# A change to a kernel

A Trainium2 kernel in raw Bass. Each change is traced through the code before it is run; then its result is given, and at the end why.

## The inputs

From the reference program:

~~~python
D_MODEL = 2048
BATCH = 1
SEQ = 256
DEPTH = 1
SSM_EXPAND = 2
SSM_D_INNER = SSM_EXPAND * D_MODEL
SSM_HEAD_DIM = 64
SSM_HEADS = SSM_D_INNER // SSM_HEAD_DIM
SSM_GROUPS = 8
SSM_HEADS_PER_GROUP = SSM_HEADS // SSM_GROUPS
SSM_STATE = 128
SSM_CONV = 4
SSM_CHUNK = 256
SSM_CONV_CH = SSM_D_INNER + 2 * SSM_GROUPS * SSM_STATE
ATT_HEAD_DIM = 64
ATT_HEADS = D_MODEL // (2 * ATT_HEAD_DIM)
ATT_QK = 2 * ATT_HEADS * ATT_HEAD_DIM
ATT_V = ATT_HEADS * 2 * ATT_HEAD_DIM
Q_BLOCK = 128
ROPE_THETA = 10000.0
FFN_HIDDEN = (((8 * D_MODEL + 2) // 3 + 255) // 256) * 256
IN_SIZES = (SSM_D_INNER, SSM_CONV_CH, SSM_HEADS, ATT_QK, ATT_QK, ATT_V, D_MODEL, D_MODEL)
IN_TOTAL = sum(IN_SIZES)
NORM_EPS = 1e-6
SUBLN_EPS = 1e-5
kernel_name = "hybrid_gated_ssd_diffattn_swiglu"
_drawn_inputs = setup_inputs
def setup_inputs(seed: int = 0) -> dict:
    key = jax.random.key(seed)
    ks = jax.random.split(key, 24)
    f32 = jnp.float32
    L = DEPTH
    def normal(k, shape, scale):
        return jax.random.normal(k, shape, f32) * scale
    dt0 = jnp.exp(jax.random.uniform(ks[5], (L, SSM_HEADS), f32, math.log(1e-3), math.log(1e-1)))
    return {
        'x': normal(ks[0], (BATCH, SEQ, D_MODEL), 1.0),
        'mix_norm_w': 1.0 + normal(ks[1], (L, D_MODEL), 0.02),
        'w_in': normal(ks[2], (L, D_MODEL, IN_TOTAL), D_MODEL ** -0.5),
        'conv_w': normal(ks[3], (L, SSM_CONV, SSM_CONV_CH), SSM_CONV ** -0.5),
        'conv_b': normal(ks[4], (L, SSM_CONV_CH), 0.02),
        'dt_bias': dt0 + jnp.log(-jnp.expm1(-dt0)),
        'a_log': jnp.log(jax.random.uniform(ks[6], (L, SSM_HEADS), f32, 1.0, 16.0)),
        'd_skip': 1.0 + normal(ks[7], (L, SSM_HEADS), 0.02),
        'ssm_norm_w': 1.0 + normal(ks[8], (L, SSM_D_INNER), 0.02),
        'w_ssm_proj': normal(ks[9], (L, SSM_D_INNER, D_MODEL), SSM_D_INNER ** -0.5),
        'q_norm_w': 1.0 + normal(ks[10], (L, ATT_HEAD_DIM), 0.02),
        'k_norm_w': 1.0 + normal(ks[11], (L, ATT_HEAD_DIM), 0.02),
        'lambda_q1': normal(ks[12], (L, ATT_HEAD_DIM), 0.1),
        'lambda_k1': normal(ks[13], (L, ATT_HEAD_DIM), 0.1),
        'lambda_q2': normal(ks[14], (L, ATT_HEAD_DIM), 0.1),
        'lambda_k2': normal(ks[15], (L, ATT_HEAD_DIM), 0.1),
        'subln_w': 1.0 + normal(ks[16], (L, 2 * ATT_HEAD_DIM), 0.02),
        'w_attn_proj': normal(ks[17], (L, ATT_V, D_MODEL), ATT_V ** -0.5),
        'w_out': normal(ks[18], (L, D_MODEL, D_MODEL), D_MODEL ** -0.5),
        'ffn_norm_w': 1.0 + normal(ks[19], (L, D_MODEL), 0.02),
        'w_ffn_gate': normal(ks[20], (L, D_MODEL, FFN_HIDDEN), D_MODEL ** -0.5),
        'w_ffn_up': normal(ks[21], (L, D_MODEL, FFN_HIDDEN), D_MODEL ** -0.5),
        'w_ffn_down': normal(ks[22], (L, FFN_HIDDEN, D_MODEL), FFN_HIDDEN ** -0.5),
    }
def setup_inputs(seed=0):
    import zlib
    import numpy as np
    out = dict(_drawn_inputs(seed))
    spreads = {}
    factors = {'conv_b': 4.219,
     'd_skip': 8.0,
     'ssm_norm_w': 5.824,
     'q_norm_w': 6.723,
     'k_norm_w': 7.165,
     'lambda_q2': 8.0,
     'subln_w': 7.018,
     'ffn_norm_w': 4.587}
    for name, (base, spread) in spreads.items():
        noise = np.random.default_rng([zlib.crc32(name.encode()), seed]).standard_normal(out[name].shape)
        drawn = base * np.exp(spread * noise) if base else spread * noise
        out[name] = __import__('jax').numpy.asarray(drawn.astype(out[name].dtype))
    for name, factor in factors.items():
        out[name] = (out[name] * factor).astype(out[name].dtype)
    return out
~~~

## The kernel

This version passes the check below. Parts that the changes do not touch are left out, as marked.

~~~python
from contextlib import ExitStack, contextmanager
import concourse.bass as bass
import numpy as np
from concourse import mybir
F32 = mybir.dt.float32
F32R = mybir.dt.float32r
BF16 = mybir.dt.bfloat16
ALU = mybir.AluOpType
ACT = mybir.ActivationFunctionType
AX = mybir.AxisListType.X
P = 128
T = 256
TT = T // P
D = 2048
KD = D // P
DI = 2 * D
KI = DI // P
HS = 64
HP = 64
G = 8
HG = HS // G
NS = 128
TAPS = 4
XBC = DI + 2 * G * NS
STARTED = 1
NA = 16
DH = 64
FF = 5632
KF = FF // P
CW = 512
CT = CW // P
UK = 2
RING = 4
LEAD = 4
UPC = KD // UK
COL_Z = 0
COL_X = DI
COL_BC = COL_X + DI
COL_DT = COL_X + XBC
COL_Q = COL_DT + HS
COL_K = COL_Q + D
COL_V = COL_K + D
COL_GS = COL_V + D
COL_GA = COL_GS + D
NORM_EPS = 1e-6
SUBLN_EPS = 1e-5
LAM_INIT = 0.8 - 0.6 * float(np.exp(-0.3 * 0))
MASKED = -1e30
C_ID, C_TRI, C_MASK_SL, C_MASK_QK, C_ROPE = 0, P, 2 * P, 3 * P, 4 * P
C_ALL = C_ROPE + TT * 2 * DH
R_CONV = 2 * (XBC // P)
R_BIAS, R_MIX, R_FFN, R_SSM, R_SUB = 0, 48, 64, 80, 112
R_ALL = 113
# ... lines 54 to 66 left out
        at = C_ROPE + t * 2 * DH
# ... lines 68 to 70 left out
    def __init__(self):
        self.base, self.n = 0, 0
    def step(self, k=1):
        self.n += k
        return self.base + self.n
    def now(self, k=0):
        return self.base + self.n + k
@contextmanager
def repeat(engine, times, counts):
    before = [t.n for t, _ in counts]
    with engine.Fori(0, times) as i:
        for (t, per), n in zip(counts, before):
            t.base, t.n = i * per + n, 0
        yield i
        for t, per in counts:
            assert t.n == per, (t.n, per)
    for (t, per), n in zip(counts, before):
        t.base, t.n = 0, n + times * per
def layer(nc, x, mix_norm_w, w_in, conv_w, conv_b, dt_bias, a_log, d_skip, ssm_norm_w, w_ssm_proj,
# ... lines 90 to 92 left out
    with ctx:
        base = -(-nc.sbuf_base // 64) * 64
        def at(name, kb, shape, dtype=F32):
            return nc.alloc_sbuf_tensor_at(name, shape, dtype, offset=base + int(kb * 1024))
        def sem(name):
            return ctx.enter_context(nc.semaphore(name))
# ... lines 99 to 124 left out
        bc_raw = at("bc_raw", 135, [P, 2 * G, T])
        bc = at("bc", 119, [P, 2 * G, T])
        merge_a = at("merge_a", 151, [P, KD, T])
        sq = at("sq", 167, [P, TT, CW])
        rot_a = at("rot_a", 171, [P, TT, CW])
        rot_b = at("rot_b", 175, [P, TT, CW])
        rope = at("rope", 179, [P, 2, TT, 2, DH])
        qk_row = at("qk_row", 181, [P, 2, 2, TT, P])
        qkT = at("qkT", 185, [P, 2, T])
        prob = at("prob", 187, [P, 2, 3 * P])
        wts = at("wts", 190, [P, 3 * P])
        wtsT = at("wtsT", 191.5, [P, 3 * P])
        o_row = at("o_row", 193, [P, TT, P])
        o_sq = at("o_sq", 198, [P, TT, P])
        att = at("att", 199, [P, 64])
        rows = at("rows", 200, [P, 3, P])
        bcast = at("bcast", 202, [P, 9, HS])
        x_row = at("x_row", 119, [P, TT, D])
        rope_in = at("rope_in", 205, [P, TT, 2, DH])
        mask_in = at("mask_in", 206, [P, P])
        yT = at("yT", 87, [P, KI, T])
        y_lo = at("y_lo", 87, [P, KI, T], F32R)
        y_hi = at("y_hi", 119, [P, KI, T], F32R)
        wdt = at("wdt", 167, [P, KD, HS])
        wdt_hi = at("wdt_hi", 171, [P, KD, HS], F32R)
        wdt_lo = at("wdt_lo", 175, [P, KD, HS], F32R)
        decay = at("decay", 167, [P, HG, 3 * P])
        acs_b = at("acs_b", 179, [P, 2, HG // 2, T])
        acs_m = at("acs_m", 187, [P, 2, HG // 2, P])
        conv_x = at("conv_x", 191, [P, CT, T])
        y_row = at("y_row", 195, [P, TT, CW])
        xdt = at("xdt", 199, [P, TT, CW])
        z_row = at("z_row", 203, [P, TT, CW])
        bT = at("bT", 147, [P, T])
        cb = at("cb", 148, [P, 3 * P])
        acsT = at("acsT", 149.5, [HS, T])
        soft = at("soft", 167, [P, 6, TT * HS])
        gate_s = at("gate_s", 167, [P, KD, T])
        m_hi = at("m_hi", 151, [P, KD, T], F32R)
        m_lo = at("m_lo", 167, [P, KD, T], F32R)
        m_row = at("m_row", 199, [P, CT, T])
        x2 = at("x2", 183, [P, TT, D])
        a_hi = at("a_hi", 87, [P, KF, T], F32R)
        a_lo = at("a_lo", 131, [P, KF, T], F32R)
        gate_f = at("gate_f", 175, [P, CT, T])
# ... lines 170 to 174 left out
        acs_dram = nc.dram_tensor("acs_scratch", (HS, T), F32, kind="Internal").ap()
        acc = [ctx.enter_context(nc.psum_tensor(f"acc{p}", [P, 2, CW], F32)) for p in range(2)]
        side = ctx.enter_context(nc.psum_tensor("side", [P, 4, CW], F32))
# ... lines 178 to 193 left out
        bc_first, bc_conv, bc_ready = sem("bc_first"), sem("bc_conv"), sem("bc_ready")
# ... lines 195 to 197 left out
        prob_ready, wts_ready, wts_T, wtsT_ready = sem("prob_ready"), sem("wts_ready"), sem("wts_T"), sem("wtsT_ready")
        pv, o_sums, o_rstd, o_ready, o_T = sem("pv"), sem("o_sums"), sem("o_rstd"), sem("o_ready"), sem("o_T")
# ... lines 200 to 202 left out
        dA_ready, acs_sum, acs_ready, acs_out = sem("dA_ready"), sem("acs_sum"), sem("acs_ready"), sem("acs_out")
        acs_in = [sem(f"acs_in{h}") for h in range(2)]
        acs_masked, decay_exp, decay_ready = sem("acs_masked"), sem("decay_exp"), sem("decay_ready")
        bT_ready, cb_sum, cb_ready = sem("bT_ready"), sem("cb_sum"), sem("cb_ready")
# ... lines 207 to 222 left out
        def _(sp):
            unit = Tally()
            def load(source, row_tile, col):
                s = unit.n
                if not (unit.n < RING and isinstance(unit.base, int)):
                    sp.wait_ge(lo_ready, unit.now(1 - RING))
                src = source[0, row_tile * P:(row_tile + UK) * P, bass.ds(col, CW)]
                sp.dma_start(w_raw[:, s % RING], src.rearrange("(k p) n -> p k n", p=P)).then_inc(raw_in[s % RING], 16)
                unit.step()
            def chunk(source, col, units=UPC):
                for u in range(units):
                    load(source, u * UK, col)
# ... lines 235 to 254 left out
            sp.wait_ge(qk_ready, 2 * D // CW)
            sp.dma_start(wdt[:], w_in[0, :, COL_DT:COL_DT + HS].rearrange("(k p) n -> p k n", p=P)).then_inc(wdt_in, 16)
            for n, first in enumerate((COL_BC, COL_GA)):
                with repeat(sp, 2, [(unit, 2 * UPC)]) as i:
                    for c in range(2):
                        for u in range(UPC):
                            if u in (4, 5):
                                a = u - 4
                                head = 8 * n + 2 * c + a
                                sp.wait_ge(qk_T, i * 4 + max(head - 1, 0) + STARTED)
                                src = qk[:, :, bass.ds(i * 4 + head, 1)].rearrange("p w o t d -> p w (o t) d")
                                sp.dma_start(qk_row[:, a], src).then_inc(row_in[a], 16)
# ... lines 267 to 288 left out
            def store(c):
                sp.wait_ge(out_ready, c + 1)
                sp.dma_start(out_v[:, :, c * CW:(c + 1) * CW], out_row[:, c % 2]).then_inc(out_done[c % 2], 16)
# ... lines 292 to 300 left out
        def _(act):
# ... lines 302 to 307 left out
            def link(instruction):
                instruction.then_inc(act_step, 1)
                act.wait_ge(act_step, own.step())
            def split_hi():
                s, r = unit.n, unit.n % RING
                act.wait_ge(raw_in[r], unit.base * (16 // RING) + 16 * (s // RING + 1))
                if not (isinstance(unit.base, int) and s < RING):
                    act.wait_ge(mm_done, unit.now(1 - RING))
                nc.scalar.activation(w_hi[:, r], w_raw[:, r], ACT.Copy).then_inc(hi_ready, 1)
                unit.step()
            def chunk_done():
                act.wait_ge(mm_done, unit.now(-LEAD))
            def sums(p):
                return acc[p][:].rearrange("p b (n t) -> p (b n) t", t=T)
# ... lines 322 to 329 left out
            def h_rounded(b):
                act.wait_ge(side_T, b + 1)
                for k in (2 * b, 2 * b + 1):
                    last = nc.scalar.activation(h_hi[:, k], side[:, b % 4, (k % 2) * T:(k % 2 + 1) * T], ACT.Copy,
                                                scale=cols[:, R_MIX + k:R_MIX + k + 1])
                last.then_inc(side_hi, 1)
            for b in range(LEAD):
                h_rounded(b)
                split_hi()
            def chunk_squares(c, head):
                for u in range(UPC):
                    split_hi()
                    if head and LEAD + u < KD // 2:
                        h_rounded(LEAD + u)
                    if head and u == LEAD:
                        act.wait_ge(bcast_in, 9 * 16)
                        nc.scalar.activation(decay_rate[:], bcast[:, 1], ACT.Exp).then_inc(lam_exps, 1)
                        act.wait_ge(lam_sums, 2)
                        nc.scalar.activation(small[:, 83:85], small[:, 81:83], ACT.Exp).then_inc(lam_exps, 1)
                chunk_done()
                nc.scalar.activation(sq[:], acc[c][:], ACT.Square).then_inc(sq_read, 1)
# ... lines 351 to 361 left out
            def conv_first_taps(source, tile, buf, n):
                return nc.scalar.activation(buf, source, ACT.Identity, bias=cols[:, bass.ds(tile + (R_BIAS + n), 1)],
                                            scale=taps[:, TAPS - 1, bass.ds(tile + n, 1)])
            def qk_transposed(h):
                act.wait_ge(qk_T, h + 1 + STARTED)
                act.wait_ge(scores, h + STARTED)
                nc.scalar.activation(qkT[:].rearrange("p w t -> p (w t)"), side[:, 0, :], ACT.Copy).then_inc(qkT_ready, 1)
            def head_exps(h, b):
                act.wait_ge(max_ready, h + 1)
                act.wait_ge(wts_ready, h + STARTED)
                for q in range(TT):
                    cut = slice(0, P) if q == 0 else slice(P, 3 * P)
                    for m in range(2):
                        n = 32 * b + 2 * q + m
                        last = nc.scalar.activation(prob[:, m, cut], side[:, 1 + m, cut], ACT.Exp, bias=att[:, n:n + 1],
                                                    accum_out=att[:, n + 4:n + 5])
                last.then_inc(prob_ready, 1)
            def weights_transposed(h):
                act.wait_ge(wts_T, h + 1 + STARTED)
                act.wait_ge(pv, h + STARTED)
                nc.scalar.activation(wtsT[:], side[:, 0, 0:3 * P], ACT.Copy).then_inc(wtsT_ready, 1)
            def output_hi(h):
                act.wait_ge(o_T, h + 1 + STARTED)
                nc.scalar.activation(ya_hi[:, bass.ds(h, 1)].rearrange("p o t -> p (o t)"), side[:, 0, 0:T], ACT.Copy,
                                     scale=small[:, 96:97]).then_inc(ya_hi_ready, 1)
            def chunk_with_heads(a):
                for u in range(UPC):
                    split_hi()
                    if u == 0:
                        qk_transposed(a)
                    if u == 1:
                        qk_transposed(a + 1)
                        head_exps(a, 0)
                    if u == 3:
                        weights_transposed(a)
                        head_exps(a + 1, 1)
                    if u == 5:
                        weights_transposed(a + 1)
                    if u >= 6:
                        output_hi(a + (u - 6))
                chunk_done()
            with repeat(act, 2, [(unit, 2 * UPC)]) as i:
                for c in range(2):
                    chunk_with_heads(i * 4 + 2 * c)
                    nc.scalar.activation(bc_raw[:, bass.ds(i * (2 * CT) + c * CT, CT)], sums(c), ACT.Copy).then_inc(acc_free[c], 1)
            act.wait_ge(wdt_in, 16)
            nc.scalar.activation(wdt_hi[:], wdt[:], ACT.Copy).then_inc(wdt_hi_ready, 1)
# ... lines 409 to 413 left out
            nc.scalar.activation(soft[:, 2], soft[:, 1], ACT.Exp).then_inc(dt_exp, 1)
            act.wait_ge(pv, NA + STARTED)
            with repeat(act, 2, [(unit, 2 * UPC)]) as i:
                for c in range(2):
                    for u in range(UPC):
                        split_hi()
                        if u == 0:
                            first = i * (2 * CT) + c * CT
                            for n in range(CT):
                                last = conv_first_taps(bc_raw[:, bass.ds(first + n, 1)], first + DI // P,
                                                       bc[:, bass.ds(first + n, 1)], n)
                            last.then_inc(bc_first, 1)
                        if u == 5:
                            act.wait_ge(bc_conv, i * 2 + (c + 1))
                            ours = bc[:, bass.ds(i * (2 * CT) + c * CT, CT)]
                            nc.scalar.activation(ours, ours, ACT.Silu).then_inc(bc_ready, 1)
            act.wait_ge(acs_sum, 1)
            nc.scalar.activation(neg_acs[:].rearrange("p t h -> p (t h)"), side[:, 1, 0:TT * HS], ACT.Copy, scale=-1.0).then_inc(acs_ready, 1)
            nc.scalar.activation(acsT[:], side[0:HS, 2, 0:T], ACT.Copy).then_inc(acs_ready, 1)
            act.wait_ge(acs_ready, 2)
            def tail_squares(g):
                act.wait_ge(y_gated, g + 1)
                for t in range(TT):
                    last = nc.scalar.activation(z_row[:, t], y_row[:, t], ACT.Square, accum_out=small[:, 4 + t:5 + t])
                last.then_inc(y_squared, 1)
            def x_chunk(g, head):
                for u in range(UPC):
                    split_hi()
                    if u == 4 and not head:
                        tail_squares(g - 1)
                    if u == 6:
                        act.wait_ge(cb_sum, g)
                        nc.scalar.activation(bT[:], bc[:, bass.ds(g, 1)].rearrange("p o t -> p (o t)"), ACT.Copy).then_inc(bT_ready, 1)
                chunk_done()
                for n in range(CT):
                    last = conv_first_taps(sums(0)[:, n], g * CT, conv_x[:, n], n)
                    if n % 2:
                        last.then_inc(conv_first, 1)
            def exps(g, hf):
                act.wait_ge(acs_masked, (g * 2 + hf + 1) * 2)
                if hf == 0:
                    act.wait_ge(y_sum, g)
                for h4 in range(HG // 2):
                    h = hf * (HG // 2) + h4
                    nc.scalar.activation(decay[:, h, 0:T], acs_b[:, hf, h4], ACT.Exp, bias=neg_acs[:, 0, bass.ds(g * HG + h, 1)])
                    last = nc.scalar.activation(decay[:, h, T:T + P], acs_m[:, hf, h4], ACT.Exp,
                                                bias=neg_acs[:, 1, bass.ds(g * HG + h, 1)])
                last.then_inc(decay_exp, 1)
            def z_chunk(g):
                for u in range(UPC):
                    split_hi()
                    if u == 1:
                        act.wait_ge(cb_sum, g + 1)
                        nc.scalar.activation(cb[:], side[:, 0, 0:3 * P], ACT.Copy).then_inc(cb_ready, 1)
                        act.wait_ge(conv_done, g + 1)
                        nc.scalar.activation(conv_x[:], conv_x[:], ACT.Silu).then_inc(xs_ready, 1)
                    if u == 2:
                        exps(g, 0)
# ... lines 472 to 476 left out
                chunk_done()
                nc.scalar.activation(z_row[:], acc[1][:], ACT.Silu).then_inc(z_ready, 1)
                act.wait_ge(z_ready, g + 1)
                nc.scalar.sem_inc(acc_free[1], 1)
# ... lines 481 to 503 left out
            def residual_hi(c):
                act.wait_ge(x2_T, c + 1)
                for n in range(CT):
                    k = c * CT + n
                    last = nc.scalar.activation(x2T_hi[:, k], side[:, 2:4].rearrange("p b (n t) -> p (b n) t", t=T)[:, n],
                                                ACT.Copy, scale=cols[:, R_FFN + k:R_FFN + k + 1])
                last.then_inc(x2_hi_ready, 1)
# ... lines 511 to 515 left out
            def gate_silu(i):
                act.wait_ge(gate_f_scaled, i + 1)
                nc.scalar.activation(gate_f[:], gate_f[:], ACT.Silu).then_inc(gate_f_ready, 1)
            def up_hi(i):
                act.wait_ge(a_ready, i + 1)
                nc.scalar.activation(a_hi[:, bass.ds(i * CT, CT)], up_f[:], ACT.Copy).then_inc(a_hi_ready, 1)
            def ffn_pair(i, head):
                for u in range(UPC):
                    split_hi()
# ... lines 525 to 544 left out
        def _(dve):
            unit, own = Tally(), Tally()
            def link(instruction):
                instruction.then_inc(dve_step, 1)
                dve.wait_ge(dve_step, own.step())
            def split_lo():
                r = unit.n % RING
                dve.wait_ge(hi_ready, unit.now(1))
                nc.vector.tensor_tensor(w_lo[:, r], w_raw[:, r], w_hi[:, r].bitcast(F32), ALU.subtract).then_inc(lo_ready, 1)
                unit.step()
            def chunk_done():
                dve.wait_ge(mm_done, unit.now(-LEAD))
            def sums(p):
                return acc[p][:].rearrange("p b (n t) -> p (b n) t", t=T)
            link(nc.vector.memset(ones[:], 1.0))
            for t in range(TT):
                dve.wait_ge(rstd_ready, t + 1)
                nc.vector.tensor_scalar(x_row[:, t], x_row[:, t], small[:, 2 + t:3 + t], None, ALU.mult).then_inc(x_normed, 1)
            dve.wait_ge(cols_ready, 2)
            def h_remainder(b):
                dve.wait_ge(side_hi, b + 1)
                for k in (2 * b, 2 * b + 1):
                    last = nc.vector.scalar_tensor_tensor(
                        out=h_lo[:, k], in0=side[:, b % 4, (k % 2) * T:(k % 2 + 1) * T], scalar=cols[:, R_MIX + k:R_MIX + k + 1],
                        in1=h_hi[:, k].bitcast(F32), op0=ALU.mult, op1=ALU.subtract)
                last.then_inc(side_lo, 1)
# ... lines 571 to 603 left out
            def per_head(tile):
                return tile.rearrange("p t (h d) -> p t h d", d=DH)
            def qk_chunk(which, i, c, head=False):
                for u in range(UPC):
                    split_lo()
# ... lines 609 to 642 left out
            def conv_other_taps(source, tile, buf, n, back):
                return nc.vector.scalar_tensor_tensor(
                    out=buf[:, back:T], in0=source[:, 0:T - back], scalar=taps[:, TAPS - 1 - back, bass.ds(tile + n, 1)],
                    in1=buf[:, back:T], op0=ALU.mult, op1=ALU.add)
            def row_maxes(h, b):
                dve.wait_ge(scores, h + 1 + STARTED)
                n = 32 * b
                nc.vector.tensor_reduce(out=att[:, n:n + 2], in_=side[:, 1:3, 0:P], op=ALU.max, axis=AX, negate=True)
                nc.vector.tensor_reduce(out=att[:, n + 2:n + 4], in_=side[:, 1:3, P:3 * P], op=ALU.max, axis=AX,
                                        negate=True).then_inc(max_ready, 1)
            def weights(h, b):
                dve.wait_ge(prob_ready, h + 1 + STARTED)
                dve.wait_ge(wts_T, h + STARTED)
                n = 32 * b
                link(nc.vector.reciprocal(att[:, n + 8:n + 12], att[:, n + 4:n + 8]))
                total = att[:, n + 4:n + 8].rearrange("p (q m) -> p q m", m=2)
                inverse = att[:, n + 8:n + 12].rearrange("p (q m) -> p q m", m=2)
                link(nc.vector.scalar_tensor_tensor(out=att[:, n + 12:n + 14], in0=inverse[:, :, 1], scalar=small[:, 80:81],
                                                    in1=total[:, :, 0], op0=ALU.mult, op1=ALU.mult))
                for q in range(TT):
                    cut = slice(0, P) if q == 0 else slice(P, 3 * P)
                    last = nc.vector.scalar_tensor_tensor(out=wts[:, cut], in0=prob[:, 1, cut], scalar=att[:, n + 12 + q:n + 13 + q],
                                                          in1=prob[:, 0, cut], op0=ALU.mult, op1=ALU.add)
                last.then_inc(wts_ready, 1)
            def head_output(h, b):
                dve.wait_ge(pv, h + 1 + STARTED)
                dve.wait_ge(o_T, h + STARTED)
                n = 32 * b
                for q in range(TT):
                    last = nc.vector.tensor_scalar(o_row[:, q], side[:, 3, q * P:(q + 1) * P], att[:, n + 8 + 2 * q:n + 9 + 2 * q],
                                                   None, ALU.mult)
                link(last)
                for q in range(TT):
                    last = nc.vector.tensor_tensor_reduce(out=o_sq[:, q], in0=o_row[:, q], in1=o_row[:, q], scale=1.0, scalar=0.0,
                                                          op0=ALU.mult, op1=ALU.add, accum_out=att[:, n + 14 + q:n + 15 + q])
                last.then_inc(o_sums, 1)
            def head_normed(h, b):
                dve.wait_ge(o_rstd, h + 1)
                for q in range(TT):
                    n = 32 * b + 18 + q
                    last = nc.vector.tensor_scalar(o_row[:, q], o_row[:, q], att[:, n:n + 1], None, ALU.mult)
                last.then_inc(o_ready, 1)
            def output_lo(h):
                dve.wait_ge(ya_hi_ready, h + 1)
                nc.vector.scalar_tensor_tensor(
                    out=ya_lo[:, bass.ds(h, 1)].rearrange("p o t -> p (o t)"), in0=side[:, 0, 0:T], scalar=small[:, 96:97],
                    in1=ya_hi[:, bass.ds(h, 1)].rearrange("p o t -> p (o t)").bitcast(F32),
                    op0=ALU.mult, op1=ALU.subtract).then_inc(ya_lo_ready, 1)
            def chunk_with_heads(a):
                for u in range(UPC):
                    split_lo()
                    if u == 1:
                        row_maxes(a, 0)
                    if u == 2:
                        weights(a, 0)
                    if u == 3:
                        row_maxes(a + 1, 1)
                    if u == 4:
                        weights(a + 1, 1)
                        head_output(a, 0)
                    if u == 5:
                        head_normed(a, 0)
                    if u == 6:
                        output_lo(a)
                        head_output(a + 1, 1)
                        head_normed(a + 1, 1)
                    if u == 7:
                        output_lo(a + 1)
            head_links = 2 * (2 + 1)
            conv_links = 2 * (TAPS - 2)
            with repeat(dve, 2, [(unit, 2 * UPC), (own, 2 * head_links)]) as i:
                for c in range(2):
                    chunk_with_heads(i * 4 + 2 * c)
            dve.wait_ge(wdt_hi_ready, 1)
            nc.vector.tensor_tensor(wdt_lo[:], wdt[:], wdt_hi[:].bitcast(F32), ALU.subtract).then_inc(wdt_ready, 1)
# ... lines 718 to 720 left out
            def steps_of_dt():
                v, mag, u, p, s, s2 = (soft[:, n] for n in range(6))
                by_tile = "p (t h) -> p t h"
                dve.wait_ge(dt_sum, 1)
                link(nc.vector.tensor_tensor(v.rearrange(by_tile, h=HS), side[:, 1, 0:TT * HS].rearrange(by_tile, h=HS),
                                             dt_bias_b[:].unsqueeze(1).broadcast_to([P, TT, HS]), ALU.add))
                nc.vector.scalar_tensor_tensor(out=mag, in0=v, scalar=-1.0, in1=v, op0=ALU.mult, op1=ALU.min).then_inc(dt_u, 1)
                dve.wait_ge(dt_exp, 1)
# ... lines 729 to 743 left out
            with repeat(dve, 2, [(unit, 2 * UPC), (own, 2 * (TAPS - 2))]) as i:
                for c in range(2):
                    for u in range(UPC):
                        split_lo()
                        if 1 <= u < TAPS:
# ... lines 749 to 756 left out
                            else:
                                last.then_inc(bc_conv, 1)
                    chunk_done()
                    gated = merge_a[:, bass.ds(i * (2 * CT) + c * CT, CT)]
                    nc.vector.tensor_tensor(gated, sums(c), gated, ALU.mult).then_inc(acc_free[c], 1)
            def tail_gated(g):
                dve.wait_ge(y_sum, g + 1)
                dve.wait_ge(skip_ready, g + 1)
                nc.vector.tensor_tensor(y_row[:], side[:, 0:2], y_row[:], ALU.add).then_inc(y_added, 1)
                dve.wait_ge(y_added, g + 1)
                dve.wait_ge(z_ready, g + 1)
                nc.vector.tensor_tensor(y_row[:], y_row[:], z_row[:], ALU.mult).then_inc(y_gated, 1)
            def tail_normed(g):
                dve.wait_ge(y_rstd, g + 1)
                for t in range(TT):
                    last = nc.vector.tensor_scalar(y_row[:, t], y_row[:, t], small[:, 8 + t:9 + t], None, ALU.mult)
                last.then_inc(y_ready, 1)
            def tail_transposed(g):
                dve.wait_ge(y_T, g + 1)
                nc.vector.tensor_tensor(yT[:, bass.ds(g * CT, CT)], side[:, 2:4].rearrange("p b (n t) -> p (b n) t", t=T),
                                        cols[:, bass.ds(g * CT + R_SSM, CT)].unsqueeze(2).broadcast_to([P, CT, T]),
                                        ALU.mult).then_inc(yT_ready, 1)
            def x_chunk(g, head):
                for u in range(UPC):
                    split_lo()
                    if not head:
                        if u == 3:
                            tail_gated(g - 1)
                        if u == 6:
                            tail_normed(g - 1)
                for b in range(2):
                    dve.wait_ge(conv_first, g * 2 + (b + 1))
                    for back in range(1, TAPS):
                        for n in (2 * b, 2 * b + 1):
                            last = conv_other_taps(sums(0)[:, n], g * CT, conv_x[:, n], n, back)
                        if back < TAPS - 1:
                            link(last)
                last.then_inc(conv_done, 1)
                dve.wait_ge(conv_done, g + 1)
                nc.vector.sem_inc(acc_free[0], 1)
            def decays(g, hf):
                dve.wait_ge(decay_exp, g * 2 + (hf + 1))
                if hf == 0:
                    dve.wait_ge(cb_ready, g + 1)
                heads = decay[:, hf * 4:hf * 4 + 4]
                nc.vector.tensor_tensor(heads, heads, cb[:].unsqueeze(1).broadcast_to([P, 4, 3 * P]), ALU.mult).then_inc(decay_ready, 1)
            def z_chunk(g, head):
                by_head = "p (h d) -> p h d"
                for u in range(UPC):
# ... lines 806 to 849 left out
            def residual_lo(c):
                dve.wait_ge(x2_hi_ready, c + 1)
                for n in range(CT):
                    k = c * CT + n
                    last = nc.vector.scalar_tensor_tensor(
                        out=x2T_lo[:, k], in0=side[:, 2:4].rearrange("p b (n t) -> p (b n) t", t=T)[:, n],
                        scalar=cols[:, R_FFN + k:R_FFN + k + 1], in1=x2T_hi[:, k].bitcast(F32), op0=ALU.mult, op1=ALU.subtract)
                last.then_inc(x2_lo_ready, 1)
            dve.wait_ge(x2_in, 16)
            for c in range(D // CW):
# ... lines 860 to 867 left out
                nc.vector.sem_inc(acc_free[c % 2], 1)
            def ffn_pair(i, head):
                for u in range(UPC):
                    split_lo()
# ... lines 872 to 898 left out
            for c in range(D // CW):
                final = c == D // CW - 1
                for u in range(KF // UK - (LEAD if final else 0)):
                    split_lo()
                dve.wait_ge(mm_done, unit.now(0 if final else -LEAD))
                if c >= 2:
                    dve.wait_ge(out_done[c % 2], 16)
# ... lines 906 to 910 left out
        def _(pool):
            own = Tally()
            def rsqrt(out, mean_of, sums_at, tmp, eps):
                n = sums_at.shape[1]
                nc.gpsimd.tensor_tensor(tmp, sums_at, constant[1 / mean_of][:, 0:n], ALU.mult).then_inc(pool_step, 1)
                pool.wait_ge(pool_step, own.step())
                nc.gpsimd.tensor_tensor(tmp, tmp, constant[eps][:, 0:n], ALU.add).then_inc(pool_step, 1)
                pool.wait_ge(pool_step, own.step())
                return nc.gpsimd.tensor_tensor(out, tmp, small[:, 64:64 + sums_at.shape[1]], ALU.pow)
# ... lines 920 to 931 left out
            with repeat(pool, NA // 2, [(own, 4)]) as i:
                for b in range(2):
                    pool.wait_ge(o_sums, i * 2 + (b + 1) + STARTED)
                    n = 32 * b
                    rsqrt(att[:, n + 18:n + 20], 2 * DH, att[:, n + 14:n + 16], att[:, n + 16:n + 18], SUBLN_EPS).then_inc(o_rstd, 1)
            def tail(g):
                pool.wait_ge(y_squared, g + 1)
                rsqrt(small[:, 8:10], CW, small[:, 4:6], small[:, 6:8], SUBLN_EPS).then_inc(y_rstd, 1)
            def loads(g):
                for hf in range(2):
                    heads = acs_dram[bass.ds(g * HG + hf * 4, 4), :]
                    pool.dma_start(acs_b[:, hf], heads.partition_broadcast(P)).then_inc(acs_in[hf], 16)
# ... lines 944 to 956 left out
            pool.wait_ge(acs_ready, 2)
            pool.dma_start(acs_dram[:], acsT[:]).then_inc(acs_out, 16)
            pool.wait_ge(acs_out, 16)
            loads(0)
# ... lines 961 to 970 left out
        def _(pe):
            unit, pair = Tally(), Tally()
            def rows_unit(p, k0, stat_hi, stat_lo, first, last):
                r = unit.n % RING
                pe.wait_ge(lo_ready, unit.step())
                for kk in range(UK):
                    for t in range(TT):
                        cut = slice(t * P, (t + 1) * P)
                        for n, (a, w) in enumerate(((stat_hi, w_hi), (stat_hi, w_lo), (stat_lo, w_hi))):
                            done = nc.tensor.matmul(acc[p][:, t], a[:, k0 + kk, cut], w[:, r, kk], start=first and kk == n == 0,
                                                    stop=last and kk == UK - 1 and n == 2)
                done.then_inc(mm_done, 1)
            def cols_unit(p, k0, mov_hi, mov_lo, first, last):
                r = unit.n % RING
                pe.wait_ge(lo_ready, unit.step())
                for kk in range(UK):
                    for c in range(CT):
                        out_at = acc[p][:, c // 2, (c % 2) * T:(c % 2 + 1) * T]
                        cut = slice(c * P, (c + 1) * P)
                        for n, (w, a) in enumerate(((w_hi, mov_hi), (w_hi, mov_lo), (w_lo, mov_hi))):
                            done = nc.tensor.matmul(out_at, w[:, r, kk, cut], a[:, k0 + kk], start=first and kk == n == 0 and c % 2 == 0,
                                                    stop=last and kk == UK - 1 and n == 2, skip_group_check=True)
                done.then_inc(mm_done, 1)
            def chunk(kind, p, hi, lo, units=UPC, between=None):
                pe.wait_ge(acc_free[p], pair.now(1))
                for u in range(units):
                    kind(p, u * UK, hi, lo, u == 0, u == units - 1)
                    if between is not None:
                        between(u)
                if p:
                    pair.step()
            def transpose(out_at, in_):
                return nc.tensor.transpose(out_at, in_, ident)
# ... lines 1004 to 1009 left out
            def h_columns(b):
                for k in (2 * b, 2 * b + 1):
                    for t in range(TT):
                        at_col = (k % 2) * T + t * P
                        last = transpose(side[:, b % 4, at_col:at_col + P], x_row[:, t, k * P:(k + 1) * P])
                last.then_inc(side_T, 1)
# ... lines 1016 to 1019 left out
            def h_between(u):
                if u + 1 < UPC:
                    pe.wait_ge(side_lo, u + 2)
                if u + 4 < KD // 2:
                    h_columns(u + 4)
# ... lines 1025 to 1030 left out
            def head_rows(h, b):
                for w in range(2):
                    for t in range(TT):
                        n = w * TT + t
                        last = transpose(side[:, 0, n * P:(n + 1) * P], qk_row[:, b, w, t])
                last.then_inc(qk_T, 1)
            def head_scores(h):
                pe.wait_ge(qkT_ready, h + 1)
                pe.wait_ge(prob_ready, h + STARTED)
                for m in range(2):
                    half = slice(m * DH, (m + 1) * DH)
                    for q in range(TT):
                        first, width = q * P, (q + 1) * P
                        nc.tensor.matmul(side[:, 1 + m, first:first + width], qkT[half, 0, q * P:(q + 1) * P],
                                         qkT[half, 1, 0:width], start=True, stop=False)
                        last = nc.tensor.matmul(side[:, 1 + m, first + width - P:first + width], ident_b[:], mask_b[:],
                                                start=False, stop=True)
                last.then_inc(scores, 1)
            def head_weights(h):
                pe.wait_ge(wts_ready, h + 1 + STARTED)
                for n in range(3):
                    last = transpose(side[:, 0, n * P:(n + 1) * P], wts[:, n * P:(n + 1) * P])
                last.then_inc(wts_T, 1)
            def head_values(h):
                pe.wait_ge(wtsT_ready, h + 1)
                pe.wait_ge(o_sums, h + STARTED)
                v0, v1 = (v_all[:, t, bass.ds(h * P, P)] for t in range(TT))
                nc.tensor.matmul(side[:, 3, 0:P], wtsT[:, 0:P], v0, start=True, stop=True)
                nc.tensor.matmul(side[:, 3, P:2 * P], wtsT[:, P:2 * P], v0, start=True, stop=False)
                nc.tensor.matmul(side[:, 3, P:2 * P], wtsT[:, 2 * P:3 * P], v1, start=False, stop=True).then_inc(pv, 1)
            def head_out(h):
                pe.wait_ge(o_ready, h + 1)
                for t in range(TT):
                    last = transpose(side[:, 0, t * P:(t + 1) * P], o_row[:, t])
                last.then_inc(o_T, 1)
            pe.wait_ge(setup_done, 1)
            def heads_between(a):
                def between(u):
                    if u == 0:
                        pe.wait_ge(row_in[0], a * 8 + 16)
                        pe.wait_ge(ya_lo_ready, a + STARTED)
                        head_rows(a, 0)
                    if u == 1:
                        head_scores(a)
                        pe.wait_ge(row_in[1], a * 8 + 16)
                        head_rows(a + 1, 1)
                    if u == 3:
                        head_weights(a)
                        head_scores(a + 1)
                    if u == 4:
                        head_values(a)
                    if u == 5:
                        head_weights(a + 1)
                    if u == 6:
                        pe.wait_ge(wtsT_ready, a + 2)
                        head_out(a)
                        head_values(a + 1)
                    if u == 7:
                        pe.wait_ge(ya_lo_ready, a + 1 + STARTED)
                        head_out(a + 1)
                return between
            for n in range(2):
                with repeat(pe, 2, [(unit, 2 * UPC), (pair, 1)]) as i:
                    for c in range(2):
                        chunk(cols_unit, c, h_hi, h_lo, between=heads_between(i * 4 + (8 * n + 2 * c)))
            def dt_products():
                pe.wait_ge(wdt_ready, 1)
                pe.wait_ge(prob_ready, NA + STARTED)
                for t in range(TT):
                    cut = slice(t * P, (t + 1) * P)
                    for k in range(KD):
                        for n, (a, w) in enumerate(((h_hi, wdt_hi), (h_hi, wdt_lo), (h_lo, wdt_hi))):
                            last = nc.tensor.matmul(side[:, 1, t * HS:(t + 1) * HS], a[:, k, cut], w[:, k],
                                                    start=k == n == 0, stop=k == KD - 1 and n == 2)
                last.then_inc(dt_sum, 1)
            def cumulative():
                pe.wait_ge(dA_ready, 1)
                nc.tensor.matmul(side[:, 1, 0:HS], tri, dA[:, 0], start=True, stop=True)
                nc.tensor.matmul(side[:, 1, HS:2 * HS], ones[:], dA[:, 0], start=True, stop=False)
                nc.tensor.matmul(side[:, 1, HS:2 * HS], tri, dA[:, 1], start=False, stop=True)
                nc.tensor.matmul(side[0:HS, 2, 0:P], dA[:, 0], tri, start=True, stop=True)
                nc.tensor.matmul(side[0:HS, 2, P:T], dA[:, 0], ones[:], start=True, stop=False)
                nc.tensor.matmul(side[0:HS, 2, P:T], dA[:, 1], tri, start=False, stop=True).then_inc(acs_sum, 1)
            def last_heads(u):
                if u == UPC - 2:
                    pe.wait_ge(ya_lo_ready, NA + STARTED)
            dt_products()
            pe.wait_ge(ya_lo_ready, NA - UK + STARTED)
            with repeat(pe, 2, [(unit, 2 * UPC), (pair, 1)]) as i:
                for c in range(2):
                    chunk(cols_unit, c, ya_hi, ya_lo, between=last_heads)
            cumulative()
            def y_products(g, hf):
                if hf == 0:
                    pe.wait_ge(decay_ready, g * 2 + 2)
                    pe.wait_ge(xdt_ready, g + 1)
                    pe.wait_ge(cb_ready, g + 1)
                for h in range(hf * 4, hf * 4 + 4):
                    cut = slice(h * HP, (h + 1) * HP)
                    nc.tensor.matmul(side[:, 0, cut], decay[:, h, 0:P], xdt[:, 0, cut], start=True, stop=True)
                    nc.tensor.matmul(side[:, 1, cut], decay[:, h, P:T], xdt[:, 0, cut], start=True, stop=False)
                    last = nc.tensor.matmul(side[:, 1, cut], decay[:, h, T:T + P], xdt[:, 1, cut], start=False, stop=True)
                if hf:
                    last.then_inc(y_sum, 1)
            def to_columns(tile, first):
                for n in range(CT):
                    for t in range(TT):
                        at_col = (n % 2) * T + t * P
                        last = transpose(side[:, 2 + n // 2, at_col:at_col + P], tile[:, t, first + n * P:first + (n + 1) * P])
                return last
            def tail_between(g):
                def between(u):
                    if u in (2, 3):
                        y_products(g, u - 2)
                return between
            def y_columns(g):
                pe.wait_ge(y_ready, g + 1)
                pe.wait_ge(xrow_ready, g + 1)
                to_columns(y_row, 0).then_inc(y_T, 1)
            def z_between(g, first=False):
                def between(u):
                    if u == 0:
# ... lines 1153 to 1159 left out
                        nc.tensor.matmul(side[:, 0, 0:T], bT[:, 0:P], c_rows, start=True, stop=True)
                        nc.tensor.matmul(side[:, 0, T:T + P], bT[:, P:T], c_late, start=True, stop=True).then_inc(cb_sum, 1)
                        if not first:
                            y_columns(g - 1)
# ... lines 1164 to 1177 left out
            def last_columns(u):
                if u == 0:
                    y_columns(G - 1)
# ... lines 1181 to 1186 left out
            def residual_columns(c):
                pe.wait_ge(x2_ready, c + 1)
                if c:
                    pe.wait_ge(x2_lo_ready, c)
                else:
                    pe.wait_ge(yT_ready, G)
                to_columns(x2, c * CW).then_inc(x2_T, 1)
            def out_between(c):
                def between(u):
                    if c == 0 and u == UPC - 3:
                        pe.wait_ge(m_lo_ready, 4)
                    if c and u == 3:
                        residual_columns(c - 1)
                return between
# ... lines 1201 to 1203 left out
            def first_ffn(u):
                if u == 1:
                    residual_columns(3)
                if u == UPC - 3:
                    pe.wait_ge(x2_lo_ready, 4)
                if u == 5:
                    pe.wait_ge(diag_ready, 1)
                    for t in range(TT):
                        last = nc.tensor.matmul(side[:, 0, t * P:(t + 1) * P], ones[:], diag[:, t], start=True, stop=True)
                    last.then_inc(rstd_T, 1)
# ... lines 1214 to 1219 left out
            def last_ffn(u):
                if u == KF // UK - 3:
                    pe.wait_ge(a_lo_ready, FF // CW)
# ... lines 1223 to 1226 left out
def kernel(**inputs):
# ... lines 1228 to 1235 left out
    aps = [nc.dram_tensor(n, a.shape, F32, kind="ExternalInput").ap() for n, a in arrays.items()]
    out = nc.dram_tensor("out", (1, T, D), F32, kind="ExternalOutput").ap()
# ... lines 1238 to 1241 left out
~~~

## The check

Each version is built for the chip and then run in the instruction-level simulator with its race detector on. The run must end, and the outputs must be finite and agree with the reference within bounds. A version can fail by a data race, a semaphore race, a deadlock, NaN or inf, wrong values, a read of memory that it has not written, or a refusal by the build. The simulator fills memory that was never written with NaN and refuses most reads of bytes that still belong to an earlier tile. The race detector takes semaphore waits and drains, with what follows from them, as order. Queue order serves between TensorE's matmuls and transposes, except in the row-tile case below; on another engine it does not order a compute instruction's write after an earlier compute instruction's read, whatever the distance. It also counts as data races, when nothing orders them, two engines on one PSUM bank and 32-partition quadrant, reads included; two matmuls from different row tiles of one tiling mode into one bank and quadrant; and two Pool instructions in which different Q7 cores both read or both write the same 16 partitions, the cores being counted from each operand's start partition. A wait on an engine's compute instruction covers its earlier compute instructions. Most reads of SBUF or PSUM bytes last written under another tensor's name are refused, padding included.

## Change 1, to the kernel above

~~~diff
--- before.py
+++ after.py
@@ -22,7 +22,7 @@
 NS = 128
 TAPS = 4
 XBC = DI + 2 * G * NS
-STARTED = 1
+STARTED = 2
 NA = 16
 DH = 64
 FF = 5632
@@ -134,7 +134,7 @@
         prob = at("prob", 187, [P, 2, 3 * P])
         wts = at("wts", 190, [P, 3 * P])
         wtsT = at("wtsT", 191.5, [P, 3 * P])
-        o_row = at("o_row", 193, [P, TT, P])
+        o_row = at("o_row", 193, [P, 2, TT, P])
         o_sq = at("o_sq", 198, [P, TT, P])
         att = at("att", 199, [P, 64])
         rows = at("rows", 200, [P, 3, P])
@@ -157,7 +157,7 @@
         z_row = at("z_row", 203, [P, TT, CW])
         bT = at("bT", 147, [P, T])
         cb = at("cb", 148, [P, 3 * P])
-        acsT = at("acsT", 149.5, [HS, T])
+        acsT = at("acsT", 185, [HS, T])
         soft = at("soft", 167, [P, 6, TT * HS])
         gate_s = at("gate_s", 167, [P, KD, T])
         m_hi = at("m_hi", 151, [P, KD, T], F32R)
@@ -392,11 +392,10 @@
                     if u == 1:
                         qk_transposed(a + 1)
                         head_exps(a, 0)
-                    if u == 3:
-                        weights_transposed(a)
+                    if u == 2:
                         head_exps(a + 1, 1)
-                    if u == 5:
-                        weights_transposed(a + 1)
+                    if u in (3, 4):
+                        weights_transposed(a + (u - 3))
                     if u >= 6:
                         output_hi(a + (u - 6))
                 chunk_done()
@@ -423,10 +422,6 @@
                                 last = conv_first_taps(bc_raw[:, bass.ds(first + n, 1)], first + DI // P,
                                                        bc[:, bass.ds(first + n, 1)], n)
                             last.then_inc(bc_first, 1)
-                        if u == 5:
-                            act.wait_ge(bc_conv, i * 2 + (c + 1))
-                            ours = bc[:, bass.ds(i * (2 * CT) + c * CT, CT)]
-                            nc.scalar.activation(ours, ours, ACT.Silu).then_inc(bc_ready, 1)
             act.wait_ge(acs_sum, 1)
             nc.scalar.activation(neg_acs[:].rearrange("p t h -> p (t h)"), side[:, 1, 0:TT * HS], ACT.Copy, scale=-1.0).then_inc(acs_ready, 1)
             nc.scalar.activation(acsT[:], side[0:HS, 2, 0:T], ACT.Copy).then_inc(acs_ready, 1)
@@ -439,10 +434,17 @@
             def x_chunk(g, head):
                 for u in range(UPC):
                     split_hi()
+                    if head and u < 2 * G // CT:
+                        act.wait_ge(bc_conv, u + 1)
+                        ours = bc[:, u * CT:(u + 1) * CT]
+                        nc.scalar.activation(ours, ours, ACT.Silu).then_inc(bc_ready, 1)
                     if u == 4 and not head:
                         tail_squares(g - 1)
                     if u == 6:
-                        act.wait_ge(cb_sum, g)
+                        if head:
+                            act.wait_ge(bc_ready, 2 * G // CT)
+                        else:
+                            act.wait_ge(cb_sum, g)
                         nc.scalar.activation(bT[:], bc[:, bass.ds(g, 1)].rearrange("p o t -> p (o t)"), ACT.Copy).then_inc(bT_ready, 1)
                 chunk_done()
                 for n in range(CT):
@@ -666,21 +668,21 @@
                 last.then_inc(wts_ready, 1)
             def head_output(h, b):
                 dve.wait_ge(pv, h + 1 + STARTED)
-                dve.wait_ge(o_T, h + STARTED)
+                dve.wait_ge(o_T, h + (STARTED - 1))
                 n = 32 * b
                 for q in range(TT):
-                    last = nc.vector.tensor_scalar(o_row[:, q], side[:, 3, q * P:(q + 1) * P], att[:, n + 8 + 2 * q:n + 9 + 2 * q],
+                    last = nc.vector.tensor_scalar(o_row[:, b, q], side[:, 3, q * P:(q + 1) * P], att[:, n + 8 + 2 * q:n + 9 + 2 * q],
                                                    None, ALU.mult)
                 link(last)
                 for q in range(TT):
-                    last = nc.vector.tensor_tensor_reduce(out=o_sq[:, q], in0=o_row[:, q], in1=o_row[:, q], scale=1.0, scalar=0.0,
+                    last = nc.vector.tensor_tensor_reduce(out=o_sq[:, q], in0=o_row[:, b, q], in1=o_row[:, b, q], scale=1.0, scalar=0.0,
                                                           op0=ALU.mult, op1=ALU.add, accum_out=att[:, n + 14 + q:n + 15 + q])
                 last.then_inc(o_sums, 1)
             def head_normed(h, b):
                 dve.wait_ge(o_rstd, h + 1)
                 for q in range(TT):
                     n = 32 * b + 18 + q
-                    last = nc.vector.tensor_scalar(o_row[:, q], o_row[:, q], att[:, n:n + 1], None, ALU.mult)
+                    last = nc.vector.tensor_scalar(o_row[:, b, q], o_row[:, b, q], att[:, n:n + 1], None, ALU.mult)
                 last.then_inc(o_ready, 1)
             def output_lo(h):
                 dve.wait_ge(ya_hi_ready, h + 1)
@@ -695,17 +697,17 @@
                         row_maxes(a, 0)
                     if u == 2:
                         weights(a, 0)
+                        row_maxes(a + 1, 1)
                     if u == 3:
-                        row_maxes(a + 1, 1)
+                        weights(a + 1, 1)
                     if u == 4:
-                        weights(a + 1, 1)
                         head_output(a, 0)
                     if u == 5:
                         head_normed(a, 0)
+                        head_output(a + 1, 1)
                     if u == 6:
+                        head_normed(a + 1, 1)
                         output_lo(a)
-                        head_output(a + 1, 1)
-                        head_normed(a + 1, 1)
                     if u == 7:
                         output_lo(a + 1)
             head_links = 2 * (2 + 1)
@@ -1058,10 +1060,10 @@
                 nc.tensor.matmul(side[:, 3, 0:P], wtsT[:, 0:P], v0, start=True, stop=True)
                 nc.tensor.matmul(side[:, 3, P:2 * P], wtsT[:, P:2 * P], v0, start=True, stop=False)
                 nc.tensor.matmul(side[:, 3, P:2 * P], wtsT[:, 2 * P:3 * P], v1, start=False, stop=True).then_inc(pv, 1)
-            def head_out(h):
+            def head_out(h, b):
                 pe.wait_ge(o_ready, h + 1)
                 for t in range(TT):
-                    last = transpose(side[:, 0, t * P:(t + 1) * P], o_row[:, t])
+                    last = transpose(side[:, 0, t * P:(t + 1) * P], o_row[:, b, t])
                 last.then_inc(o_T, 1)
             pe.wait_ge(setup_done, 1)
             def heads_between(a):
@@ -1074,20 +1076,20 @@
                         head_scores(a)
                         pe.wait_ge(row_in[1], a * 8 + 16)
                         head_rows(a + 1, 1)
+                    if u == 2:
+                        head_scores(a + 1)
                     if u == 3:
                         head_weights(a)
-                        head_scores(a + 1)
                     if u == 4:
                         head_values(a)
+                        head_weights(a + 1)
                     if u == 5:
-                        head_weights(a + 1)
+                        head_values(a + 1)
                     if u == 6:
-                        pe.wait_ge(wtsT_ready, a + 2)
-                        head_out(a)
-                        head_values(a + 1)
+                        head_out(a, 0)
                     if u == 7:
                         pe.wait_ge(ya_lo_ready, a + 1 + STARTED)
-                        head_out(a + 1)
+                        head_out(a + 1, 1)
                 return between
             for n in range(2):
                 with repeat(pe, 2, [(unit, 2 * UPC), (pair, 1)]) as i:
~~~

### Trace

1. The hunks in order.
 - `STARTED` goes from 1 to 2, a shift on the waits of qk_T, scores, wts_ready, wts_T, pv, o_T, prob_ready, o_sums and ya_lo_ready.
 - `o_row` gains a slot axis, 1 to 2 KiB at 193. `acsT` moves from 149.5 to 185.
 - ACT `chunk_with_heads`: exps(a+1) moves to u=2, weights_transposed to u=3 and 4.
 - The Silu of bc moves from the ya loop into `x_chunk` with `head`; at u=6 a bc_ready wait replaces cb_sum there.
 - DVE: the o_T wait is loosened by one, `o_row[:, b, q]` is used, and items move.
 - PE: `head_out(h, b)`, items move, and `wait_ge(wtsT_ready, a + 2)` at u=6 goes.

2. `STARTED`. Every printed wait on the nine semaphores carries it: SP `i * 4 + max(head - 1, 0) + STARTED`, Pool `i * 2 + (b + 1) + STARTED`, PE `NA - UK + STARTED`. Those without it (qkT_ready, max_ready, wtsT_ready, o_rstd, o_ready, ya_hi_ready) count from 0 before and after. The starting increments are in omitted lines; they must already follow the constant for these waits to balance, and nothing printed contradicts that. With a start of 2, the first loosened wait is o_T >= 0 + 1, met by the start alone.

3. Space for `o_row`: 2·2·128·4 = 2048 B, 193 to 195. wtsT ends at 193; o_sq begins at 198; y_row (195) and x2 (183) belong to later phases. conv_x (191 to 195) covers it, but ACT writes conv_x only after the mm_done of an x chunk, behind PE's head_out(15), which waited o_ready. A wait on PE covers its earlier transposes. Among printed names nothing else is live there.

4. `acsT` at 185 to 186 sits in qkT (185 to 187) and in acs_b's second half (183 to 187). Can a write cross a read?
 - qkT: its last reader is PE head_scores(15); ACT writes acsT after `wait_ge(acs_sum, 1)`, later on PE. Closed.
 - acs_b: Pool waits acs_ready 2, sends acsT to DRAM, waits `acs_out, 16`, then `loads(0)`. The Trainium skill's DMA page says the full 16 means that all data landed, so acsT has been read. The 64 partitions the DMA reads are the ones ACT wrote as acsT. Closed.
 The old place lay in bc_raw (135 to 151), and ACT no longer waits for bc_conv before writing acsT, so the move fits the removed block.

5. PE order for a pair a, a+1 is now: u0 rows(a); u1 scores(a), rows(a+1); u2 scores(a+1); u3 weights(a); u4 values(a), weights(a+1); u5 values(a+1); u6 out(a); u7 out(a+1). Does every write to bank 0 follow the last read?
 - rows(a): ya_lo_ready a+S, so output_lo(a-1) is done, itself after output_hi.
 - rows(a+1): scores(a) has waited qkT_ready a+1.
 - weights(a): scores(a+1) has waited qkT_ready a+2.
 - weights(a+1): values(a) has waited wtsT_ready a+1.
 - out(a): values(a+1) at u5 waits `wtsT_ready, h + 1` = a+2, which replaces the removed line.
 - out(a+1): ya_lo_ready a+1+S.
 All closed.

6. Banks 1 and 2: scores(a+1) at u2 waits prob_ready a+1+S, so exps(a) has read, and exps(a) waited max_ready, so row_maxes(a) has too. Bank 3: values(a+1) waits o_sums a+1+S, and head_output(a)'s reduce follows its bank-3 reads through `link`. No two engines meet in a bank.

7. Can the new order hang? Each engine's items at step u hold back its own u+1, so each step has to resolve within itself.
 - u1: scores(a) takes qkT(a); ACT's qk_transposed(a+1) takes qk_T a+2+S and scores a+1+S; row_maxes(a), then exps(a).
 - u2: DVE weights(a) takes prob(a) from u1; PE scores(a+1); row_maxes(a+1); ACT exps(a+1) takes max_ready a+2 and wts_ready a+1+S, both from DVE's u2.
 - u3: PE weights(a), ACT transposed(a), DVE weights(a+1) on prob(a+1) and wts_T a+1+S.
 - u4: values(a), weights(a+1); ACT transposed(a+1) on pv a+1+S; DVE head_output(a).
 - u5: values(a+1) on o_sums a+1+S from u4; head_normed(a) through Pool; head_output(a+1).
 - u6: out(a), output_hi(a), output_lo(a), with head_normed(a+1) ahead on DVE needing only Pool.
 - u7: out(a+1) after output_lo(a).
 For rows(a+1), SP's row load sits near unit 5, whose ring waits need at most lo of u1, issued before DVE blocks there. For a = 0, 6 and 14 the same numbers shift. No cycle.

8. The two `o_row` slots. head_output(h, b) waits o_T >= h+S-1, which is h-1 head_outs, heads 0 to h-2. h=2: 3, so head 0 has left slot 0; h=15: 16, so head 13 has left slot 1. The parity fits, since a is even and `head_out(a, 0)`, `head_out(a + 1, 1)` match. The in-place head_normed follows its readers through o_sums, Pool and o_rstd.

9. Shared single buffers.
 - o_sq: head_output(a+1) rewrites it after head_normed(a) waited o_rstd a+1, hence after o_sums(a).
 - prob: exps(a+1) waits wts_ready a+1+S.
 - wts: weights(a+1) waits wts_T a+1+S.
 - wtsT: transposed(a+1) waits pv a+1+S.
 - att: heads use columns 32·b apart, so weights(a+1) before head_output(a) leaves a's inverses alone.
 - Links per pair stay at 2·(2+1) = 6, so Tally's assertion holds.

10. The moved Silu. 2·G // CT = 4, so u = 0..3 wait bc_conv 1..4, and DVE raises it once per ya chunk, four in all. Does ACT wait on a DVE that waits on ACT? ACT issues its ya splits and all four bc_first increments before `x_chunk`, so DVE's four convolutions need nothing that ACT does there. bT (147) and later cb (148) lie over bc_raw; both come after bc_conv 4. At u=6 `bc_ready` 4 orders the Silus before the copy to bT, and the skipped cb_sum wait was for 0. Part of z_between is omitted; any PE reader there that waits bT_ready is covered, since bT follows the Silus on ACT. Two of the four bc_ready increments are no longer in a loop, but the total is still 4.

11. Weighing. No fault follows from the printed lines. What remains is unseen: the starting increments, unlisted tensors at 194 and 185, and an early wait on bc_ready. The riskiest new access is head_output's write to `o_row[:, b, q]` under the loosened wait, closed by o_T >= h+1 at S = 2 together with the alternating slots; next is acsT inside acs_b, closed by `pool.wait_ge(acs_out, 16)`. The forecast is a pass.

Verdict before the run: it passes the check (chance of passing: 87 in 100).

### Result

The version passed the check.

## Why change 1 passed

A near version failed with a data race:

~~~text
RaceCondition: Single-core race (core 0)
WRITE(acsT_109) without proper synchronization with prior op READ(bc_raw_74) which is DVE instruction #598, but this WRITE is only synchronized with DVE instructions through #595.
[cut]
~~~

From that version to this one:

~~~diff
--- before.py
+++ after.py
@@ -158,5 +158,5 @@
         bT = at("bT", 147, [P, T])
         cb = at("cb", 148, [P, 3 * P])
-        acsT = at("acsT", 149.5, [HS, T])
+        acsT = at("acsT", 185, [HS, T])
         soft = at("soft", 167, [P, 6, TT * HS])
         gate_s = at("gate_s", 167, [P, KD, T])
@@ -442,5 +442,8 @@
                         tail_squares(g - 1)
                     if u == 6:
-                        act.wait_ge(cb_sum, g)
+                        if head:
+                            act.wait_ge(bc_ready, 2 * G // CT)
+                        else:
+                            act.wait_ge(cb_sum, g)
                         nc.scalar.activation(bT[:], bc[:, bass.ds(g, 1)].rearrange("p o t -> p (o t)"), ACT.Copy).then_inc(bT_ready, 1)
                 chunk_done()
~~~

The place that broke most easily is `acsT`. Its write on ScalarE used to follow `act.wait_ge(bc_conv, i * 2 + (c + 1))` in the ya loop. This change moves that wait and the Silu into `x_chunk`, which is later than the write.

At 149.5 KiB `acsT` takes 1 KiB inside `bc_raw` (135 to 151): the second half of its tile 14 and the first half of tile 15, both in the last chunk. The near version left it there. Its message names WRITE(acsT_109) against READ(bc_raw_74), DVE instruction #598, with the write ordered only through #595; the read is likely a convolution tap of that chunk. `acsT = at("acsT", 185, [HS, T])` removes the overlap.

The new place is safe too. `qkT`'s last PE read precedes `acs_sum`, and `pool.wait_ge(acs_out, 16)` precedes `loads(0)`, which refills `acs_b` there.

The message's rule is that a write over another tensor's bytes must be synchronised with the earlier reader. The printed path through PE's last `lo_ready` wait to `acs_sum` does not cover that read: DVE splits `LEAD` = 4 units ahead of PE, so the split PE waits for there is the one DVE issues at u=3 of its last ya chunk, before the taps of u=3.

The new `bc_ready` wait orders the Silus before the copy to `bT` on the same engine. The near version ran without it, but the only fault its message shows is the one on `acsT`, so what the lack of this wait alone does is not shown.

On a chip. No chip run of this version is shown, and a pass in the simulator leaves that open.

The trace in hindsight. The forecast was right. Step 4 decided it: `acsT` left `bc_raw` because the `bc_conv` wait no longer precedes its write, and its new bytes are closed by `acs_sum` and `acs_out`.

Step 10 is false in "Two of the four bc_ready increments are no longer in a loop": all four left the `repeat` loop, 2 trips of 2 chunks, for u = 0 to 3 of `x_chunk`. The total of 4 stands.

Nor does `acs_sum` put all four convolutions behind it: in the near message the write after it was ordered only through #595. The `bc_conv` waits make the Silu safe regardless.

Step 2 rested on unprinted starting increments, and step 10 on part of `z_between`; the pass settles both for the simulator.

To carry over. When a semaphore wait moves later on an engine, list the writes it used to precede and check whether any lands on bytes the awaited engine still reads under another name, as `acsT` did inside `bc_raw`.
